# A change to a kernel

A Trainium2 kernel in raw Bass. Each change is traced through the code before it is run; then its result is given, and at the end why.

## The inputs

From the reference program:

~~~python
D_MODEL = 1024
BATCH = 1
SEQ = 512
DEPTH = 2
D_MIX = D_MODEL
DN_HEADS = 4
DN_DK = 128
DN_DV = 128
DN_CONV = 4
DN_CHUNK = 64
DN_WIDTH = DN_HEADS * DN_DV
DN_KEY_WIDTH = DN_HEADS * DN_DK
GLA_HEADS = 4
GLA_DK = 64
GLA_DV = 128
GLA_GATE_RANK = 16
GLA_TAU = 16.0
GLA_CHUNK = 16
GLA_WIDTH = GLA_HEADS * GLA_DV
GLA_KEY_WIDTH = GLA_HEADS * GLA_DK
IN_SIZES = (DN_KEY_WIDTH, DN_KEY_WIDTH, DN_WIDTH,
            DN_WIDTH,
            DN_HEADS, DN_HEADS,
            GLA_KEY_WIDTH, GLA_KEY_WIDTH, GLA_WIDTH,
            GLA_WIDTH,
            GLA_GATE_RANK)
D_IN_PROJ = 3 * 512 + 512 + 4 + 4 + 256 + 256 + 512 + 512 + 16
DEEPNORM_ALPHA = (2.0 * DEPTH) ** 0.25
DEEPNORM_BETA = (8.0 * DEPTH) ** -0.25
NORM_EPS = 1e-6
N_MIXERS = 3
BLOCK = 128
EPS = 1e-6
NEG = -1e30
SB_HEADS = 16
SB_HEAD_DIM = 64
DIL_GROUPS = ((128, 1), (512, 4), (2048, 16))
DIL_HEADS = 8
DIL_HEAD_DIM = 64
N_BUCKETS = 32
BUCKET_MAX_DIST = 2048
MLA_HEADS = 16
MLA_Q_RANK = 384
def setup_inputs(seed=0):
    out = dict(first_inputs(seed))
    for name, value in second_inputs(seed + 1).items():
        if name != "x":
            out[name + "_2"] = value
    return out
def setup_inputs(seed=0):
    import zlib
    import numpy as np
    out = dict(_drawn_inputs(seed))
    spreads = {}
    factors = {'gla_gate_b': 3.691, 'dn_norm_g': 7.785, 'gla_norm_g': 8.0}
    for name, (base, spread) in spreads.items():
        noise = np.random.default_rng([zlib.crc32(name.encode()), seed]).standard_normal(out[name].shape)
        drawn = base * np.exp(spread * noise) if base else spread * noise
        out[name] = __import__('jax').numpy.asarray(drawn.astype(out[name].dtype))
    for name, factor in factors.items():
        out[name] = (out[name] * factor).astype(out[name].dtype)
    return out
~~~

## The kernel

This version passes the check below. Parts that the changes do not touch are left out, as marked.

~~~python
import math
from collections import Counter, namedtuple
from contextlib import ExitStack, contextmanager
import numpy as np
import concourse.bass as bass
from concourse import mybir
F32 = mybir.dt.float32
F32R = mybir.dt.float32r
I32 = mybir.dt.int32
ALU = mybir.AluOpType
ACT = mybir.ActivationFunctionType
AX_X = mybir.AxisListType.X
P = 128
T = 512
D = 1024
KD = D // P
TT = T // P
LAYERS = 2
CHUNK = 2048
NORM_EPS = 1e-6
HEADS = 4
QKV = 12
# ... lines 23 to 25 left out
PROJ_CHUNKS = 14
OUT_CHUNKS = 4
HYBRID_CHUNKS = PROJ_CHUNKS + OUT_CHUNKS
SB_HEADS = 16
SB_CHUNKS = 12
DIL_HEADS = 8
DIL_GROUPS = 3
# ... lines 33 to 50 left out
C_TAP, C_GB, C_DNG, C_GLG, C_LNG, C_LNB, C_ALOG, C_DTB, C_SMALL = np.cumsum(
# ... lines 52 to 64 left out
K_IDENT, K_ONES, K_NEGTRI, K_NEGONES, K_SPREAD = [P * n for n in range(5)]
K_EPS = K_SPREAD + 4 * P
# ... lines 67 to 79 left out
def constants():
# ... lines 81 to 83 left out
    c[:, K_ONES:K_ONES + P] = 1
# ... lines 85 to 94 left out
    for n, s in enumerate(LEVELS):
# ... lines 96 to 113 left out
def phase(nc, *names, landed=()):
# ... lines 115 to 123 left out
    USED[:] = [*sems.values(), *landed]
# ... lines 125 to 130 left out
    for held in HELD:
        held.close()
    USED.clear()
    HELD.clear()
def groups(eng, first, end, total, body):
    if first == 0:
        body(0)
        first = 1
    last = end == total and total > 1
    end -= last
    if end - first == 1:
        body(first)
    elif end > first:
        with eng.Fori(first, end) as i:
# ... lines 145 to 150 stand in the diff
    def __init__(self, k, weights, base, chunks, cols, pieces, inputs, source, ahead, ready=0):
        self.ahead, self.next_landed = ahead, k.next_landed
        self.ready = ready
        self.raw, self.whi, self.wlo = k.raw, k.whi, k.wlo
        self.landed = k.landed
        self.weights, self.base, self.chunks, self.cols = weights, base, chunks, cols
        self.pieces = pieces
        self.inputs, self.source = inputs, source
        self.ahi, self.alo = k.ahi, k.alo
        self.k = k
    def load(self, sp, s, between=None):
        def body(i):
            for u in range(2):
                c = 2 * i + u
                if not static(c) or c - 1 > self.ready:
                    sp.wait_ge(s.split, c - 1 - self.ready)
                elif c - 1 > 0 and self.ready == 0:
                    sp.wait_ge(s.split, c - 1)
                sp.dma_start(self.raw[:, u, 0:self.cols], self.weights[self.base + c]).then_inc(self.landed[u], 16)
# ... lines 170 to 172 left out
        if between is not None:
# ... lines 174 to 177 left out
        if self.ahead is not None:
            weights, index, cols = self.ahead
            for u in range(2):
                sp.wait_ge(s.split, self.chunks - 1 + u - self.ready)
                sp.dma_start(self.raw[:, u, 0:cols], weights[index + u]).then_inc(self.next_landed[u], 16)
    def input_high(self, act, s, first=0, end=None):
        for k in range(first, end or self.inputs):
            act.copy(self.ahi[:, k], self.source[:, k]).then_inc(s.in_hi, 1)
    def high(self, act, s, c, u):
        act.wait_ge(self.landed[u], 8 * (c - u) + 16)
        if not (static(c) and c < 2):
            act.wait_ge(s.made, self.pieces * (c - 1))
        act.copy(self.whi[:, u, 0:self.cols], self.raw[:, u, 0:self.cols]).then_inc(s.high, 1)
    def input_low(self, dve, s, first=0, end=None):
        for k in range(first, end or self.inputs):
            dve.wait_ge(s.in_hi, k + 1)
            dve.tensor_tensor(self.alo[:, k], self.source[:, k], self.ahi[:, k].bitcast(F32),
                              ALU.subtract).then_inc(s.in_lo, 1)
    def low(self, dve, s, c, u):
        dve.wait_ge(s.high, c + 1 - self.ready)
        dve.tensor_tensor(self.wlo[:, u, 0:self.cols], self.raw[:, u, 0:self.cols],
                          self.whi[:, u, 0:self.cols].bitcast(F32), ALU.subtract).then_inc(s.split, 1)
    def split(self, pe, s, c):
        if c >= self.ready:
            pe.wait_ge(s.split, c + 1 - self.ready)
    def next_high(self, act, s):
        act.wait_ge(self.next_landed[0], 16)
        act.wait_ge(s.made, self.pieces * (self.chunks - 1))
        act.copy(self.whi[:, 0], self.raw[:, 0]).then_inc(s.next_high, 1)
    def next_low(self, dve, s):
        dve.wait_ge(s.next_high, 1)
        dve.tensor_tensor(self.wlo[:, 0], self.raw[:, 0], self.whi[:, 0].bitcast(F32), ALU.subtract).then_inc(s.next_low, 1)
    def next_half_high(self, act, s, used, count):
        act.wait_ge(self.next_landed[1], 16)
        act.wait_ge(used, count)
        act.copy(self.whi[:, 1, 0:HALF], self.raw[:, 1, 0:HALF]).then_inc(s.next_high, 1)
    def next_half_low(self, dve, s):
        dve.wait_ge(s.next_high, 2)
        dve.tensor_tensor(self.wlo[:, 1, 0:HALF], self.raw[:, 1, 0:HALF], self.whi[:, 1, 0:HALF].bitcast(F32),
# ... lines 217 to 226 left out
    def feature_tile(self, pe, out, u, block0, blocks, k0, start, stop, split=None):
        for b in range(blocks):
            hi, lo = self.block(u, block0 + b)
            k = k0 + b
            if split is not None:
                pe.wait_ge(split, k + 1)
            pe.matmul(out, hi, self.ahi[:, k], start=start and b == 0, stop=False)
            pe.matmul(out, hi, self.alo[:, k], start=False, stop=False)
            mm = pe.matmul(out, lo, self.ahi[:, k], start=False, stop=stop and b == blocks - 1)
        return mm
# ... lines 237 to 252 left out
        for _ in range(WAKE):
            pe.matmul(self.k.ps[:, 6], self.k.x[:, 0, 0:P], self.k.x[:, 1], start=True, stop=True)
    def products(self, pe, s, i, ps, freed=None, per_tile=1):
# ... lines 256 to 264 left out
    def token_products(self, pe, s, i, ps, tokens=None):
# ... lines 266 to 273 left out
GEMM = ("split", "in_hi", "in_lo", "high", "made", "freed")
# ... lines 275 to 280 left out
        k.landed, k.next_landed = k.next_landed, k.landed
def hybrid_projections(nc, k, layer, h, gla):
    ps, par, con, x = k.ps, h.par, k.con, k.x
    ident, ones, eps = con[:, K_IDENT:K_IDENT + P], con[:, K_ONES:K_ONES + P], con[:, K_EPS:K_EPS + 1]
# ... lines 285 to 289 left out
    with operands(nc, k, KD), ExitStack() as stack, phase(
# ... lines 291 to 294 left out
            landed=k.landed if layer else [*k.landed, *k.x_landed, k.first_params, k.late]) as s:
        y = stack.enter_context(sbuf(nc, "conv", [P, 4, T], F32))
        sq = stack.enter_context(sbuf(nc, "squares", [P, 4, T], F32))
# ... lines 298 to 303 left out
        st = Stream(k, k.w_stream, layer * HYBRID_CHUNKS, PROJ_CHUNKS, CHUNK, 2, KD, x,
                    None, 1 if layer else 0)
# ... lines 306 to 310 left out
        q, kk = h.gqk[:, 0:2], h.gqk[:, 2:4]
# ... lines 312 to 322 left out
        with nc.Block() as block:
# ... lines 324 to 337 left out
            def _(pe):
                def pair(j):
# ... lines 340 to 349 left out
                    cols = slice(t * P, (t + 1) * P)
                    for hd in range(HEADS):
                        rows = slice(64 * (hd % 2), 64 * (hd % 2) + 64)
# ... lines 353 to 457 left out
            def _(act):
# ... lines 459 to 483 left out
                def square(j):
# ... lines 485 to 628 left out
            def _(dve):
# ... lines 630 to 646 left out
                def apart(n):
                    size = LEVELS[n]
                    low, up = (part(bsum, n) for part in (lower, upper))
                    fl, fu = (part(fall[:, n % 2], n) for part in (lower, upper))
                    middle = low[:, :, size - 1:size].to_broadcast([P, T // size, size])
# ... lines 652 to 762 left out
def delta_gates(nc, k, h, a):
    ps, par, con = k.ps, h.par, k.con
    ident, incl = con[:, K_IDENT:K_IDENT + P], k.hcon[:, H_INCL:H_INCL + P]
    q, kk, v = h.qkv[:, 0:4], h.qkv[:, 4:8], h.qkv[:, 8:12]
    with ExitStack() as stack, phase(
# ... lines 768 to 775 left out
        last = sb("to_last", [P, 2, HEADS, TT])
        with nc.Block() as block:
# ... lines 778 to 839 left out
            def _(pe):
# ... lines 841 to 870 left out
                for n in range(2 * TT):
                    cols = slice((n % TT) * P, (n % TT + 1) * P)
# ... lines 873 to 880 left out
def solve(nc, k, layer, h, a):
    ps, con = k.ps, k.con
    ident = con[:, K_IDENT:K_IDENT + P]
    n_levels = len(LEVELS)
    last = n_levels - 1
# ... lines 886 to 888 left out
    with ExitStack() as stack, phase(
# ... lines 890 to 892 left out
        def bank(n):
            return ps[:, n].rearrange("p (h i) -> p h i", h=HEADS)
# ... lines 895 to 906 left out
        with nc.Block() as block:
# ... lines 908 to 972 left out
            def _(act):
                zeros = ps[:, 2:6].rearrange("p b i -> p (b i)")
                act.activation(zeros, k.hcon[:, 0:4 * T], ACT.Copy, scale=0.0).then_inc(s.zero_both, 1)
                for m in range(first_step, steps):
                    n, t = m // TT, m % TT
                    act.wait_ge(s.left, m + 1)
                    if n == last:
                        act.copy(cx[half:, t, :, 0:half], left_bank(t)[half:, :, 0:half]).then_inc(s.left_copy, 1)
                    elif n == mid:
                        act.copy(lower(cx[:, t], n), lower(left_bank(t), n)).then_inc(s.left_copy, 1)
                    else:
                        act.copy(cx[:, t], left_bank(t)).then_inc(s.left_copy, 1)
            @block.vector
            def _(dve):
                def first(t):
                    identity = ident.unsqueeze(1).to_broadcast([P, HEADS, P])
                    dve.wait_ge(s.left, t + 1)
                    dve.tensor_tensor(x[:, t], identity, left_bank(t), ALU.subtract).then_inc(s.inv, 1)
                    dve.tensor_tensor(xt[:, t], identity, ct[:, t], ALU.subtract).then_inc(s.inv_t, 1)
                def update(n, t):
                    dve.wait_ge(s.both, 4 * (n - 1) + t + 1)
                    if n == last:
                        xu, new = xt[0:half, t, :, half:], both_bank(t, 1)[0:half, :, half:]
                    elif n == mid:
                        lo, hi = halves(0)
                        xl = x[hi, t, :, lo]
                        dve.tensor_tensor(xl, xl, both_bank(t, 0)[hi, :, lo], ALU.subtract).then_inc(s.inv, 1)
                        xu = xt[lo, t, :, hi]
                        dve.tensor_tensor(xu, xu, both_bank(t, 1)[lo, :, hi], ALU.subtract)
                        lo, hi = halves(1)
                        xu, new = xt[lo, t, :, hi], both_bank(t, 1)[lo, :, hi]
                    else:
                        xl = lower(x[:, t], n)
                        dve.tensor_tensor(xl, xl, lower(both_bank(t, 0), n), ALU.subtract).then_inc(s.inv, 1)
                        xu, new = upper(xt[:, t], n), upper(both_bank(t, 1), n)
                    dve.tensor_tensor(xu, xu, new, ALU.subtract).then_inc(s.inv_t, 1)
                dve.memset(ps[:, 0:2], 0.0).then_inc(s.zero_left, 1)
                for t in range(TT):
                    first(t)
                for m in range(first_step, steps):
                    update(m // TT, m % TT)
            @block.gpsimd
            def _(pool):
                for n in range(mid):
                    mask = level_mask_of(k.hcon, n).unsqueeze(1).to_broadcast([P, HEADS, P])
                    for t in range(0 if n else COUPLED, TT):
                        if n:
                            pool.wait_ge(s.left, 4 * (n - 1) + t + 1)
                            pool.wait_ge(s.inv_t, t + 1)
                        pool.tensor_tensor(ct[:, t], a.at[:, t], mask, ALU.mult).then_inc(s.coupling, 1)
# ... lines 1023 to 1029 stand in the diff
        copied = lambda mixer: s.gla_out_copy if mixer else s.out_copy
        def bank(n):
            return ps[:, n].rearrange("p (h i) -> p h i", h=HEADS)
        with nc.Block() as block:
            @block.tensor
            def _(pe):
                def gla_adds(t):
                    for hd in range(HEADS):
                        mm = pe.matmul(bank(4 + 2 * (t % 2))[:, hd], gla.k_end[:, t, hd // 2],
                                       h.gv[:, t, hd * P:(hd + 1) * P], start=True, stop=True)
                    mm.then_inc(s.gla_added, 1)
                def gla_outputs(t, heads, last):
                    cols = slice(t * P, (t + 1) * P)
                    for hd in heads:
                        out = bank(5 + 2 * (t % 2))[:, hd]
                        if t:
# ... lines 1046 to 1053 stand in the diff
                    if t:
                        pe.wait_ge(s.state, HEADS * (t - 1) + 1)
                        for hd in range(HEADS):
                            mm = pe.matmul(bank(0)[:, hd], a.kbg[:, hd, cols], st[:, hd], start=True, stop=True)
                        mm.then_inc(s.carried, 1)
                        if t < end:
                            gla_adds(t)
                        pe.wait_ge(s.rest, t)
                    for hd in range(HEADS):
                        mm = pe.matmul(bank(1)[:, hd], a.inv_t[:, t, hd], z[:, hd] if t else a.vb[:, t, hd],
                                       start=True, stop=True)
                    mm.then_inc(s.solved, 1)
# ... lines 1066 to 1072 stand in the diff
                    pe.wait_ge(s.values, t + 1)
                    if t < end:
                        for hd in range(HEADS):
                            mm = pe.matmul(bank(2)[:, hd], a.kdec[:, t, hd], vn[:, hd], start=True, stop=True)
                        mm.then_inc(s.added, 1)
                    if t >= 1:
                        pe.wait_ge(s.out_copy, t)
                    for hd in range(HEADS):
                        if t:
# ... lines 1082 to 1138 stand in the diff
                    act.wait_ge(s.solved, t + 1)
                    if t >= 1:
                        act.wait_ge(s.out, t)
                    act.copy(vn[:], bank(1)).then_inc(s.values, 1)
                    act.wait_ge(s.out, t + 1)
                    act.copy(h.qkv[:, 0:HEADS, t * P:(t + 1) * P], bank(3)).then_inc(s.out_copy, 1)
# ... lines 1145 to 1153 stand in the diff
                    for mixer in range(2):
                        heads, cols = slice(mixer * HEADS, (mixer + 1) * HEADS), slice(t * P, (t + 1) * P)
# ... lines 1156 to 1161 stand in the diff
    o = h.qkv
# ... lines 1163 to 1169 stand in the diff
        inv = stack.enter_context(sbuf(nc, "inverse_norm", [P, 4, T], F32))
# ... lines 1171 to 1177 stand in the diff
            @block.sync
            def _(sp):
                sp.dma_start(before[:], k.x_parked).then_inc(s.residual, 16)
                st.load(sp, s)
            @block.tensor
            def _(pe):
                def sums(mixer):
                    for hd in range(HEADS):
                        mm = pe.matmul(ps[strip(hd), mixer], ones[:, 0:ROW_TILE], squares[HEADS * mixer + hd],
                                       start=True, stop=True)
                    mm.then_inc(s.square_sum, 1)
                def spread(mixer):
                    pe.wait_ge(s.inv_norm, mixer + 1)
                    if mixer:
                        pe.wait_ge(s.gained, HEADS)
                    for hd in range(HEADS):
                        mm = pe.matmul(ps[:, 4 + hd], con[strip(hd), K_FIRST:K_FIRST + P], inv[strip(hd), mixer],
                                       start=True, stop=True)
                    mm.then_inc(s.spread, 1)
# ... lines 1197 to 1227 stand in the diff
                    act.wait_ge(s.inv_ln, mixer + 1)
                    act.activation(inv[:, mixer], inv[:, mixer], ACT.Exp, scale=-0.5).then_inc(s.inv_norm, 1)
                for j in range(KD):
                    act.wait_ge(s.gained, j + 1)
                    st.input_high(act, s, j, j + 1)
                st.high(act, s, 2, 0)
                act.wait_ge(s.middle_sum, 1)
                act.mul(middle, ps[:, 0], 1.0 / (early * P)).then_inc(s.middle, 1)
                st.high(act, s, 3, 1)
                for tile in range(KD):
                    act.wait_ge(s.centred, tile + 1)
                    act.activation(before[:, tile], x[:, tile], ACT.Square).then_inc(s.square, 1)
                    if tile == 5:
                        st.next_high(act, s)
                act.wait_ge(s.rest, 1)
# ... lines 1243 to 1245 left out
                act.activation(rest, rest, ACT.Ln, bias=eps).then_inc(s.deviation_ln, 1)
                act.wait_ge(s.deviation_ln, 1)
                act.activation(k.norm[:, 1], rest, ACT.Exp, scale=-0.5).then_inc(s.deviation, 1)
            @block.gpsimd
            def _(pool):
                pool.wait_ge(s.freed, early)
                pool.tensor_tensor(some, x[:, 0], x[:, 1], ALU.add).then_inc(s.first_sum, 1)
                for tile in range(1, KD - 1):
                    if tile > early:
                        pool.wait_ge(s.centred, tile + 1)
                        if tile > early + 1:
                            pool.wait_ge(s.rest_sum, tile - early - 1)
                        pool.tensor_tensor(rest, rest if tile > early + 1 else x[:, early], x[:, tile], ALU.add) \
                            .then_inc(s.rest_sum, 1)
                    pool.wait_ge(s.square, tile + 1)
                    if tile > 1:
                        pool.wait_ge(s.squares_sum, tile - 1)
                    pool.tensor_tensor(sq, sq if tile > 1 else before[:, 0], before[:, tile], ALU.add) \
                        .then_inc(s.squares_sum, 1)
            @block.vector
            def _(dve):
# ... lines 1267 to 1272 stand in the diff
                        gained(j + 1)
                    st.input_low(dve, s, j, j + 1)
                dve.wait_ge(s.residual, 16)
                for tile in range(early):
                    dve.wait_ge(s.made, tile + 1)
                    dve.scalar_tensor_tensor(x[:, tile], before[:, tile], ALPHA, ps[:, tile],
                                             ALU.mult, ALU.add).then_inc(s.freed, 1)
                st.low(dve, s, 2, 0)
                def shifted(tile):
                    dve.scalar_tensor_tensor(before[:, tile], before[:, tile], ALPHA, middle, ALU.mult, ALU.subtract) \
                        .then_inc(s.shifted, 1)
                def centred(tile):
                    if tile < early:
                        dve.tensor_tensor(x[:, tile], x[:, tile], middle, ALU.subtract).then_inc(s.centred, 1)
                        return
                    dve.wait_ge(s.shifted, tile - early + 1)
                    dve.wait_ge(s.made, tile + 1)
                    dve.tensor_tensor(x[:, tile], before[:, tile], ps[:, tile], ALU.add).then_inc(s.centred, 1)
                def left_over(tile):
                    dve.tensor_tensor(x[:, tile], x[:, tile], k.norm[:, 0], ALU.subtract).then_inc(s.left_over, 1)
                dve.wait_ge(s.freed, early)
                dve.wait_ge(s.middle, 1)
                centred(0)
                centred(1)
                for tile in range(early, KD, 2):
                    shifted(tile)
                    shifted(tile + 1)
                    centred(tile)
                    if tile == early:
                        st.low(dve, s, 3, 1)
                    elif tile == KD - 2:
                        st.next_low(dve, s)
                    centred(tile + 1)
                dve.wait_ge(s.mean, 1)
                dve.wait_ge(s.square, KD)
                left_over(0)
                dve.wait_ge(s.mean_squared, 1)
                dve.wait_ge(s.squares, 1)
                dve.scalar_tensor_tensor(rest, ps[:, 2], 1.0 / D, some, ALU.mult, ALU.subtract).then_inc(s.variance, 1)
                left_over(1)
                left_over(2)
def square_tile(act, s, sq, source, tile, ready):
# ... lines 1315 to 1317 left out
    act.activation(sq[:, tile % 3], source[:, tile], ACT.Square).then_inc(s.square, 1)
def add_squares(eng, s, sq, total, tiles=KD):
    for tile in range(1, tiles):
        eng.wait_ge(s.square, tile + 1)
        if tile > 1:
            eng.wait_ge(s.added, tile - 1)
        eng.tensor_tensor(total[:], total[:] if tile > 1 else sq[:, 0], sq[:, tile % 3], ALU.add).then_inc(s.added, 1)
def total_of_squares(pe, k, s, ready):
    ones = k.con[:, K_ONES:K_ONES + P]
    pe.wait_ge(s.added, KD - 2)
    pe.matmul(k.ps[:, 7], ones, k.total, start=True, stop=False)
    pe.wait_ge(s.square, KD)
    pe.matmul(k.ps[:, 7], ones, k.last_square, start=False, stop=True).then_inc(ready, 1)
def inverse_root(act, k, ready, log_done, done, out=None):
    act.wait_ge(ready, 1)
    act.activation(k.norm[:, 0], k.ps[:, 7], ACT.Ln, bias=k.con[:, K_EPS:K_EPS + 1], scale=1.0 / D).then_inc(log_done, 1)
    act.wait_ge(log_done, 1)
    act.activation(k.norm[:, 0] if out is None else out, k.norm[:, 0], ACT.Exp, scale=-0.5).then_inc(done, 1)
def output_product(nc, k, weights, base, source, out, ahead):
    ps = k.ps
    chunks, per, banks = OUT_CHUNKS, 2, 4
    with operands(nc, k, KD), ExitStack() as stack, phase(
            nc, *GEMM, "square", "added", "out_sum", "inv_ln", "inv_out", "next_high", "next_low", landed=k.landed) as s:
        sq = stack.enter_context(sbuf(nc, "squares", [P, 3, T], F32))
        st = Stream(k, weights, base, chunks, CHUNK, per, KD, source, ahead)
# ... lines 1343 to 1394 left out
def hybrid_layer(nc, k, layer):
    with ExitStack() as stack:
        def sb(name, shape):
            return stack.enter_context(sbuf(nc, name, shape, F32))
        h = named(
            par=k.params[:, layer], w2=k.gate_w2[:, layer],
            qkv=sb("qkv", [P, QKV, T]), gqk=sb("gla_qk", [P, 4, T]),
            gv=sb("gla_v", [P, TT, T]), ba=sb("beta_decay_logits", [P, TT * 8]),
            beta=sb("beta", [P, TT, HEADS]), g=sb("log_decay", [P, TT, HEADS]), gcol=sb("g_column", [P, TT, HEADS]))
        with ExitStack() as inner:
# ... lines 1405 to 1409 left out
            a = named(
# ... lines 1411 to 1413 left out
                elast=sb2("chunk_decay", [P, HEADS, TT]))
            delta_gates(nc, k, h, a)
            solve(nc, k, layer, h, a)
            squares = h.qkv[:, 2 * HEADS:3 * HEADS], h.gqk[:]
# ... lines 1418 to 1436 left out
    ps, x = k.ps, k.x
# ... lines 1438 to 1478 left out
def stick_projections(nc, k, squares, qk, v):
    ps, con, x = k.ps, k.con, k.x
    ones, eps, ident = con[:, K_ONES:K_ONES + P], con[:, K_EPS:K_EPS + 1], con[:, K_IDENT:K_IDENT + P]
# ... lines 1482 to 1484 left out
    def gain(j):
        return k.second[:, C_GAIN + j:C_GAIN + j + 1]
    with operands(nc, k, KD), ExitStack() as stack, phase(
# ... lines 1488 to 1490 left out
        st = Stream(k, k.w_stream, AT_STICK, SB_CHUNKS, CHUNK, 2, KD, x, (k.w_stream, AT_STICK_OUT, CHUNK), 1)
        def bank(tile):
            return ps[:, tile % banks]
        with nc.Block() as block:
# ... lines 1495 to 1498 left out
            def _(pe):
                def freed(tile):
                    last = tile - banks
# ... lines 1502 to 1614 left out
def stick_attention(nc, k, qk, v, out):
    ps, con = k.ps, k.con
# ... lines 1617 to 1620 left out
    with ExitStack() as stack, phase(nc, "z", "capped", "exp", "log", "softplus", "masked", "later", "sums", "weights",
# ... lines 1622 to 1630 left out
        with nc.Block() as block:
            @block.sync
            def _(sp):
                for g, w in enumerate(BIAS_WIDTH):
                    rows = bass.AP(k.bias_rows.tensor, g * DIL_HEADS * 384, [[384, DIL_HEADS], [0, P], [1, w]])
# ... lines 1636 to 1638 left out
            def _(pe):
                def scores(u):
# ... lines 1641 to 1643 left out
                    for y in range(2):
                        rows = slice(64 * y, 64 * y + 64)
# ... lines 1646 to 1732 left out
            def _(pool):
# ... lines 1734 to 1737 left out
                for u in range(n_units + 1):
                    if u < n_units:
# ... lines 1740 to 1745 left out
                        new, old = later[:, (u + 1) % 2], later[:, u % 2]
# ... lines 1747 to 1757 left out
def feed_forward(nc, k, layer, m, ahead):
    ps, con, x = k.ps, k.con, k.x
    ones, eps = con[:, K_ONES:K_ONES + P], con[:, K_EPS:K_EPS + 1]
# ... lines 1761 to 1771 left out
    def gain(which, j):
        at = C_GAIN + (4 * layer + which) * KD + j
        return k.second[:, at:at + 1]
    with operands(nc, k, KD), ExitStack() as stack, phase(
# ... lines 1776 to 1778 left out
            landed=k.landed) as s:
        def sb(name, shape, dtype=F32):
            return stack.enter_context(sbuf(nc, name, shape, dtype))
        ahi, alo, raw, whi, wlo = k.ahi, k.alo, k.raw, k.whi, k.wlo
# ... lines 1783 to 1785 left out
        sq = up.rearrange("p a y t -> p (a y) t")
# ... lines 1787 to 1789 left out
        def load(sp, c):
            if c > 2:
                sp.wait_ge(s.split, c - 2)
            if c >= chunks:
                weights, index, cols = ahead
# ... lines 1795 to 1801 left out
        def high(act, c):
            if c >= chunks:
                return
            if c == 1:
                act.wait_ge(k.landed[1], 16)
                act.copy(whi[:, 1, HALF:], raw[:, 1, HALF:]).then_inc(s.high, 1)
                return
            cols = CHUNK if is_up(c) else down_cols
            act.wait_ge(k.landed[c % 2], 16 * (c // 2 + 1))
            if c >= 2:
                act.wait_ge(s.made, tiles_before(c - 1))
            act.copy(whi[:, c % 2, 0:cols], raw[:, c % 2, 0:cols]).then_inc(s.high, 1)
        def low(dve, c):
            if c >= chunks:
                return
            if c == 1:
                dve.wait_ge(s.high, 1)
                dve.tensor_tensor(wlo[:, 1, HALF:], raw[:, 1, HALF:], whi[:, 1, HALF:].bitcast(F32),
                                  ALU.subtract).then_inc(s.split, 1)
                return
            cols = CHUNK if is_up(c) else down_cols
            dve.wait_ge(s.high, c)
            dve.tensor_tensor(wlo[:, c % 2, 0:cols], raw[:, c % 2, 0:cols], whi[:, c % 2, 0:cols].bitcast(F32),
                              ALU.subtract).then_inc(s.split, 1)
# ... lines 1826 to 1832 left out
        with nc.Block() as block:
# ... lines 1834 to 1838 left out
            def _(pe):
# ... lines 1840 to 1858 left out
                for c in range(2, chunks):
# ... lines 1860 to 1875 left out
                    elif at == DOWN_BLOCKS:
                        pe.wait_ge(s.freed, tiles_before(c) - banks + 2)
                        early = 4
# ... lines 1879 to 2045 left out
def unit_scores(pe, out, q, kk, unit):
    g, t, h0, heads, keys = unit
    for hd in range(h0, h0 + heads):
        rows = slice(64 * (hd % 2), 64 * (hd % 2) + 64)
        at = (hd - h0) // 2 * keys * P
        f = 4 * g + hd // 2
        mm = pe.matmul(out[:, hd % 2, at:at + keys * P], q[rows, f, t * P:(t + 1) * P],
                       kk[rows, f, (t + 1 - keys) * P:(t + 1) * P], start=True, stop=True)
    return mm
def unit_biases(tables, scores, unit):
    g, t, h0, heads, keys = unit
# ... lines 2057 to 2061 left out
def unit_exp(act, scores, top, total, unit, hd):
    g, t, h0, heads, keys = unit
# ... lines 2064 to 2066 left out
def dilated_projections(nc, k, m, inv, squares, q, kk, v, tables, sc, top, total):
    ps, con, x = k.ps, k.con, k.x
    ones, eps, ident = con[:, K_ONES:K_ONES + P], con[:, K_EPS:K_EPS + 1], con[:, K_IDENT:K_IDENT + P]
# ... lines 2070 to 2072 left out
    def gain(which, j):
# ... lines 2074 to 2079 left out
    with operands(nc, k, KD), ExitStack() as stack, phase(
# ... lines 2081 to 2084 left out
        st = Stream(k, k.w_stream, AT_DILATED, DIL_CHUNKS, CHUNK, 2, KD, x, (k.w_stream, AT_DILATED_OUT, CHUNK), 1)
        def bank(tile):
            return ps[:, tile % banks]
        with nc.Block() as block:
# ... lines 2089 to 2106 left out
            def _(pe):
                def freed(tile):
                    last = tile - banks
# ... lines 2110 to 2185 left out
            def _(dve):
# ... lines 2187 to 2225 left out
                for n, unit in enumerate(units):
                    dst, tab = unit_biases(tables, sc[:, n], unit)
                    g, t, h0, heads, keys = unit
# ... lines 2229 to 2251 left out
def dilated_scores(nc, k, q, kk, v, tables, num, stats, early, top, total):
    ps, con = k.ps, k.con
# ... lines 2254 to 2260 left out
        first, low, den, e, prod = w.first, w.low, w.den, w.e, w.prod
        rest = stats[:, TT:].rearrange("p (g t) y h -> p g t y h", g=2)
# ... lines 2263 to 2380 left out
    ps, con = k.ps, k.con
    ident = con[:, K_IDENT:K_IDENT + P]
    spread = con[:, K_SPREAD:K_SPREAD + 4 * P].rearrange("p (c n) -> p c n", c=4)
# ... lines 2384 to 2393 left out
        sq = sb("squares", [P, 3, T])
        st = Stream(k, k.w_stream, AT_DILATED_OUT, DIL_OUT_CHUNKS, CHUNK, 4, TT, ps, ahead)
        def bank(tile):
            return (tile + TT) % (2 * TT)
# ... lines 2398 to 2501 left out
def start(nc, k, x_t, w_stream, layer_params, gate_w2, second_params, rel_bias, bucket_onehot, consts):
# ... lines 2503 to 2505 left out
    k.bias_rows = nc.dram_tensor("bias_rows", (DIL_GROUPS, DIL_HEADS, 384), F32, kind="Internal").ap()
# ... lines 2507 to 2509 left out
        rows = k.first_rows
# ... lines 2511 to 2540 left out
def program(nc, x_t, w_stream, w_down, layer_params, gate_w2, second_params, rel_bias, bucket_onehot, consts, out_t):
# ... lines 2542 to 2544 left out
    with ExitStack() as stack:
# ... lines 2546 to 2548 left out
        k.w_stream, k.w_down = w_stream, w_down
        k.con, k.x, k.raw = sb("constants", [P, N_SHARED]), sb("residual", [P, KD, T]), sb("weights_raw", [P, 2, CHUNK])
        k.second = sb("second_parameters", [P, N_SECOND])
        k.whi = stack.enter_context(sbuf(nc, "weights_high", [P, 2, CHUNK], F32R))
        k.wlo = stack.enter_context(sbuf(nc, "weights_low", [P, 2, CHUNK], F32R))
        k.norm = sb("mean_and_inverse", [P, 2, T])
        k.ps = stack.enter_context(nc.psum_tensor("psum", [P, 8, T], F32))
        k.landed, k.next_landed = [[stack.enter_context(nc.semaphore(f"weights_landed_{n}_{u}")) for u in range(2)]
                                   for n in range(2)]
        k.late = stack.enter_context(nc.semaphore("late_loaded"))
        k.first_params = stack.enter_context(nc.semaphore("first_parameters_loaded"))
        k.x_landed = [stack.enter_context(nc.semaphore(f"x_landed_{u}")) for u in range(2)]
# ... lines 2561 to 2589 left out
        qkv, z, ba, gqk, gv, gz, gr = (w[:, a:b] for a, b in zip(at[:-1], at[1:]))
# ... lines 2591 to 2624 left out
~~~

## The check

Each version is built for the chip and then run in the instruction-level simulator with its race detector on. The run must end, and the outputs must be finite and agree with the reference within bounds. A version can fail by a data race, a semaphore race, a deadlock, NaN or inf, wrong values, a read of memory that it has not written, or a refusal by the build. The simulator fills memory that was never written with NaN and refuses most reads of bytes that still belong to an earlier tile. The race detector takes semaphore waits and drains, with what follows from them, as order. Queue order serves between TensorE's matmuls and transposes, except in the row-tile case below; on another engine it does not order a compute instruction's write after an earlier compute instruction's read, whatever the distance. It also counts as data races, when nothing orders them, two engines on one PSUM bank and 32-partition quadrant, reads included; two matmuls from different row tiles of one tiling mode into one bank and quadrant; and two Pool instructions in which different Q7 cores both read or both write the same 16 partitions, the cores being counted from each operand's start partition. A wait on an engine's compute instruction covers its earlier compute instructions. Most reads of SBUF or PSUM bytes last written under another tensor's name are refused, padding included.

## Change 1, to the kernel above

~~~diff
--- before.py
+++ after.py
@@ -145,6 +145,9 @@
             body(i)
     if last:
         body(total - 1)
+def idle_products(pe, k, bank, count):
+    for _ in range(count):
+        pe.matmul(k.ps[:, bank], k.con[:, K_ONES:K_ONES + P], k.con[:, 0:T], start=True, stop=True)
 def static(i):
     return isinstance(i, int)
 class Stream:
@@ -1023,7 +1026,7 @@
 def scans(nc, k, h, a, gla, squares):
     ps = k.ps
     with ExitStack() as stack, phase(nc, "zero", "carried", "rest", "solved", "values", "out", "out_copy", "added", "state",
-                                     "gla_out", "gla_out_copy", "gla_added", "gla_state", "squared", "high", "split", "gated") as s:
+                                     "gla_out", "gla_out_copy", "gla_added", "gla_state", "squared", "high", "split", "gated", "gla_early") as s:
         z, vn, gst = [a.at[:, n] for n in range(1, TT)]
         states = [a.at[:, 0], stack.enter_context(sbuf(nc, "state_of_odd_chunks", [P, HEADS, P], F32))]
         end = TT - 1
@@ -1046,8 +1049,7 @@
                             pe.matmul(out, gst[:, hd], gla.q_sum[:, hd // 2, cols], start=True, stop=False)
                         mm = pe.matmul(out, h.gv[:, t, hd * P:(hd + 1) * P], gla.scores[:, t, 2 * (hd % 2) + hd // 2],
                                        start=t == 0, stop=True)
-                    if last:
-                        mm.then_inc(s.gla_out, 1)
+                    mm.then_inc(s.gla_out if last else s.gla_early, 1)
                 for t in range(TT):
                     cols = slice(t * P, (t + 1) * P)
                     st = states[t % 2]
@@ -1066,7 +1068,7 @@
                     if t == 0:
                         gla_adds(t)
                     else:
-                        pe.wait_ge(s.gla_state, 2 + HEADS * (t - 1))
+                        pe.wait_ge(s.gla_state, HEADS * t - 2)
                     if t >= 2:
                         pe.wait_ge(s.gla_out_copy, t - 1)
                     gla_outputs(t, (0, 1), False)
@@ -1082,57 +1084,64 @@
                             pe.matmul(bank(3)[:, hd], st[:, hd], a.qg[:, hd, cols], start=True, stop=False)
                         mm = pe.matmul(bank(3)[:, hd], vn[:, hd], a.attn[:, t, hd], start=t == 0, stop=True)
                     mm.then_inc(s.out, 1)
+                    if t > 1:
+                        pe.wait_ge(s.gla_state, 2 + HEADS * (t - 1))
                     gla_outputs(t, (2, 3), True)
             @block.vector
             def _(dve):
                 def split_low(u):
                     dve.wait_ge(s.high, u + 1)
                     dve.tensor_tensor(k.wlo[:, u], k.raw[:, u], k.whi[:, u].bitcast(F32), ALU.subtract).then_inc(s.split, 1)
-                def gated(t):
-                    for mixer, gain in enumerate((C_DNG, C_GLG)):
-                        heads, cols = slice(mixer * HEADS, (mixer + 1) * HEADS), slice(t * P, (t + 1) * P)
-                        dve.wait_ge(copied(mixer), t + 1)
-                        dve.scalar_tensor_tensor(k.x[:, heads, cols], h.qkv[:, heads, cols], h.par[:, gain:gain + 1],
-                                                 k.x[:, heads, cols], ALU.mult, ALU.mult).then_inc(s.gated, 1)
-                dve.memset(gst[:], 0.0).then_inc(s.zero, 1)
-                for t in range(TT):
-                    if t:
-                        dve.wait_ge(s.carried, t)
-                        dve.tensor_tensor(z[:], a.vb[:, t], bank(0), ALU.subtract).then_inc(s.rest, 1)
-                        if t < end:
-                            split_low(t - 1)
-                        gated(t - 1)
-                    if t == end:
-                        for mixer in range(2):
-                            heads, cols = slice(mixer * HEADS, (mixer + 1) * HEADS), slice(t * P, (t + 1) * P)
-                            dve.wait_ge(copied(mixer), t + 1)
-                            dve.tensor_tensor(squares[mixer][:, :, cols], h.qkv[:, heads, cols], h.qkv[:, heads, cols],
-                                              ALU.mult).then_inc(s.squared, 1)
-                        gated(t)
-                        break
+                def rest(t):
+                    dve.wait_ge(s.carried, t)
+                    dve.tensor_tensor(z[:], a.vb[:, t], bank(0), ALU.subtract).then_inc(s.rest, 1)
+                def state(t):
                     old, new = states[t % 2], states[(t + 1) % 2]
                     dve.wait_ge(s.added, t + 1)
                     if t == 0:
                         dve.tensor_copy(new[:], bank(2)).then_inc(s.state, 1)
-                    else:
-                        dve.wait_ge(s.out, t)
-                        for hd in range(HEADS):
-                            dve.scalar_tensor_tensor(new[:, hd], old[:, hd], a.elast[:, hd, t:t + 1], bank(2)[:, hd],
-                                                     ALU.mult, ALU.add).then_inc(s.state, 1)
-                    dve.wait_ge(s.gla_added, t + 1)
-                    if t == 0:
-                        dve.wait_ge(s.zero, 1)
-                        for y in range(2):
-                            rows = slice(64 * y, 64 * y + 64)
-                            dve.tensor_copy(gst.rearrange("p (f y) i -> p y f i", y=2)[rows, y],
-                                            bank(4).rearrange("p (f y) i -> p y f i", y=2)[rows, y]).then_inc(s.gla_state, 1)
-                        continue
-                    dve.wait_ge(s.gla_out, t + 1)
+                        return
+                    dve.wait_ge(s.out, t)
                     for hd in range(HEADS):
+                        dve.scalar_tensor_tensor(new[:, hd], old[:, hd], a.elast[:, hd, t:t + 1], bank(2)[:, hd],
+                                                 ALU.mult, ALU.add).then_inc(s.state, 1)
+                def gla_state(t, heads):
+                    for hd in heads:
                         rows = slice(64 * (hd % 2), 64 * (hd % 2) + 64)
                         dve.scalar_tensor_tensor(gst[rows, hd], gst[rows, hd], gla.f_last[rows, hd // 2, t:t + 1],
                                                  bank(4 + 2 * (t % 2))[rows, hd], ALU.mult, ALU.add) \
                             .then_inc(s.gla_state, 1)
+                dve.memset(gst[:], 0.0).then_inc(s.zero, 1)
+                state(0)
+                dve.wait_ge(s.gla_added, 1)
+                dve.wait_ge(s.zero, 1)
+                for y in range(2):
+                    rows = slice(64 * y, 64 * y + 64)
+                    dve.tensor_copy(gst.rearrange("p (f y) i -> p y f i", y=2)[rows, y],
+                                    bank(4).rearrange("p (f y) i -> p y f i", y=2)[rows, y]).then_inc(s.gla_state, 1)
+                for t in range(1, end):
+                    rest(t)
+                    if t > 1:
+                        gla_state(t - 1, (2, 3))
+                    gate_outputs(dve, s, k, h, t - 1, (0,), copied)
+                    dve.wait_ge(s.gla_added, t + 1)
+                    dve.wait_ge(s.gla_early, t)
+                    gla_state(t, (0, 1))
+                    state(t)
+                    if t == 1:
+                        split_low(0)
+                    else:
+                        gate_outputs(dve, s, k, h, t - 2, (1,), copied)
+                        gate_outputs(dve, s, k, h, t - 1, (1,), copied)
+                    dve.wait_ge(s.gla_out, t + 1)
+                rest(end)
+                gla_state(end - 1, (2, 3))
+                gate_outputs(dve, s, k, h, end - 1, (0, 1), copied)
+                for mixer in range(2):
+                    heads, cols = slice(mixer * HEADS, (mixer + 1) * HEADS), slice(end * P, (end + 1) * P)
+                    dve.wait_ge(copied(mixer), end + 1)
+                    dve.tensor_tensor(squares[mixer][:, :, cols], h.qkv[:, heads, cols], h.qkv[:, heads, cols],
+                                      ALU.mult).then_inc(s.squared, 1)
             @block.scalar
             def _(act):
                 for t in range(TT):
@@ -1145,9 +1154,9 @@
                     act.wait_ge(s.gla_out, t + 1)
                     act.copy(h.qkv[:, HEADS:2 * HEADS, t * P:(t + 1) * P], bank(5 + 2 * (t % 2))) \
                         .then_inc(s.gla_out_copy, 1)
-                    if t < 2:
-                        act.wait_ge(k.landed[t], 16)
-                        act.copy(k.whi[:, t], k.raw[:, t]).then_inc(s.high, 1)
+                    if t == 0:
+                        act.wait_ge(k.landed[0], 16)
+                        act.copy(k.whi[:, 0], k.raw[:, 0]).then_inc(s.high, 1)
             @block.gpsimd
             def _(pool):
                 for t in range(end):
@@ -1156,6 +1165,14 @@
                         pool.wait_ge(copied(mixer), t + 1)
                         pool.tensor_tensor(squares[mixer][:, :, cols], h.qkv[:, heads, cols], h.qkv[:, heads, cols],
                                            ALU.mult).then_inc(s.squared, 1)
+def gate_outputs(dve, s, k, h, t, mixers, copied=None):
+    for mixer in mixers:
+        gain = C_GLG if mixer else C_DNG
+        heads, cols = slice(mixer * HEADS, (mixer + 1) * HEADS), slice(t * P, (t + 1) * P)
+        if copied is not None:
+            dve.wait_ge(copied(mixer), t + 1)
+        dve.scalar_tensor_tensor(k.x[:, heads, cols], h.qkv[:, heads, cols], h.par[:, gain:gain + 1],
+                                 k.x[:, heads, cols], ALU.mult, ALU.mult).then_inc(s.gated, 1)
 def norms_and_output(nc, k, layer, h, squares):
     ps, con, par, x = k.ps, k.con, h.par, k.x
     ones, eps = con[:, K_ONES:K_ONES + P], con[:, K_EPS:K_EPS + 1]
@@ -1163,7 +1180,7 @@
     together = KD - 3
     steps = [(c, kk) for kk in range(together) for c in range(2)] + [(c, kk) for c in range(2) for kk in range(together, KD)]
     with operands(nc, k, KD), ExitStack() as stack, phase(
-            nc, *GEMM, "residual", "square_sum", "inv_ln", "inv_norm", "spread", "gained", "first_sum", "middle_sum", "middle", "shifted", "left_over", "centred", "square",
+            nc, *GEMM, "residual", "square_sum", "inv_ln", "inv_norm", "spread", "gained", "gated", "first_sum", "middle_sum", "middle", "shifted", "left_over", "centred", "square",
             "rest_sum", "squares_sum", "rest", "squares", "mean", "mean_squared", "variance", "deviation_ln", "deviation",
             "next_high", "next_low", landed=k.landed) as s:
         before = stack.enter_context(sbuf(nc, "residual_back", [P, KD, T], F32))
@@ -1171,7 +1188,7 @@
         early = 2
         some, rest, sq, middle = [inv[:, n] for n in range(4)]
         st = Stream(k, k.w_stream, layer * HYBRID_CHUNKS + PROJ_CHUNKS, OUT_CHUNKS, CHUNK, 2, KD, o,
-                    (k.w_stream, (layer + 1) * HYBRID_CHUNKS, CHUNK), 2)
+                    (k.w_stream, (layer + 1) * HYBRID_CHUNKS, CHUNK), 1)
         def strip(hd):
             return slice(ROW_TILE * hd, ROW_TILE * (hd + 1))
         with nc.Block() as block:
@@ -1197,31 +1214,38 @@
                 sums(0)
                 sums(1)
                 spread(0)
+                idle_products(pe, k, 3, 2)
                 for c, kk in steps:
                     if c == 0:
                         pe.wait_ge(s.in_lo, kk + 1)
+                    elif kk == 0:
+                        st.split(pe, s, 1)
                     for n in range(2):
                         mm = st.feature_tile(pe, ps[:, 2 * c + n], c, KD * n + kk, 1, kk, kk == 0, kk == KD - 1)
                         if kk == KD - 1:
                             mm.then_inc(s.made, 1)
-                    if (c, kk) == (1, 2):
+                    if (c, kk) == (1, 0):
                         spread(1)
                 pe.wait_ge(s.first_sum, 1)
                 pe.matmul(ps[:, 0], ones, some, start=True, stop=True).then_inc(s.middle_sum, 1)
                 for c in range(2, OUT_CHUNKS):
                     st.split(pe, s, c)
                     for n in range(2):
-                        st.feature_tile(pe, ps[:, 2 * c + n], c % 2, KD * n, KD, 0, True, True).then_inc(s.made, 1)
-                pe.wait_ge(s.rest_sum, KD - early - 2)
-                pe.matmul(ps[:, 1], ones, rest, start=True, stop=False)
-                pe.wait_ge(s.squares_sum, KD - 2)
-                pe.matmul(ps[:, 2], ones, sq, start=True, stop=False)
+                        for kk in range(KD):
+                            mm = st.feature_tile(pe, ps[:, 2 * c + n], c % 2, KD * n + kk, 1, kk, kk == 0, kk == KD - 1)
+                            if (2 * c + n, kk) == (KD - 1, KD - 2):
+                                pe.wait_ge(s.rest_sum, KD - early - 2)
+                                pe.matmul(ps[:, 1], ones, rest, start=True, stop=False)
+                                pe.wait_ge(s.squares_sum, KD - 2)
+                                pe.matmul(ps[:, 2], ones, sq, start=True, stop=False)
+                        mm.then_inc(s.made, 1)
                 pe.wait_ge(s.centred, KD)
                 pe.matmul(ps[:, 1], ones, x[:, KD - 1], start=False, stop=True).then_inc(s.rest, 1)
                 pe.wait_ge(s.square, KD)
                 pe.matmul(ps[:, 2], ones, before[:, KD - 1], start=False, stop=True).then_inc(s.squares, 1)
             @block.scalar
             def _(act):
+                st.high(act, s, 1, 1)
                 for mixer in range(2):
                     act.wait_ge(s.square_sum, mixer + 1)
                     act.activation(inv[:, mixer], ps[:, mixer], ACT.Ln, bias=eps, scale=1.0 / P).then_inc(s.inv_ln, 1)
@@ -1267,6 +1291,9 @@
                 def gained(j):
                     dve.wait_ge(s.spread, j // HEADS + 1)
                     dve.tensor_tensor(o[:, j], x[:, j], ps[:, 4 + j % HEADS], ALU.mult).then_inc(s.gained, 1)
+                gate_outputs(dve, s, k, h, TT - 1, (0, 1))
+                st.low(dve, s, 1, 1)
+                dve.wait_ge(s.gated, 2)
                 gained(0)
                 for j in range(KD):
                     if j + 1 < KD:
~~~

### Trace

1. Hunks in order.
 - New helper `idle_products` (constants into a named PSUM bank).
 - `scans` gains semaphore `gla_early`.
 - `gla_outputs` now increments `gla_out` or `gla_early` on every call.
 - The PE wait before heads (0, 1) is rewritten, and a second `gla_state` wait is added before heads (2, 3).
 - The vector program of `scans` is rebuilt from `rest`, `state`, `gla_state` and `gate_outputs`. Only `split_low(0)` stays, and chunk 3 is gated later.
 - ACT splits only weight chunk 0.
 - `gate_outputs` becomes a function.
 - `norms_and_output` gains `gated`, uses `ready` 1, adds idle products on bank 3, moves `spread(1)`, interleaves the bank 1 and 2 sums with the last tile, adds `st.high(act, s, 1, 1)` and `st.low(dve, s, 1, 1)`, and gates chunk 3.

2. PE wait rewrite. `HEADS * t - 2` gives 2, 6, 10 for t = 1, 2, 3. The old `2 + HEADS * (t - 1)` gives 2, 6, 10 as well, so the values are identical. The later wait `if t > 1` repeats 6 and 10 and adds nothing.

3. Could these waits deadlock? DVE `gla_state` increments are 2 at t = 0 (two copies), 4 after `gla_state(1, (0, 1))`, and 6 after `gla_state(1, (2, 3))`. The last runs in iteration 2 behind `rest(2)`, which needs `carried` 2. PE issues that matmul group at t = 2 before its wait for 6. At t = 3, `rest(3)` needs `carried` 3, which PE issues before its wait for 10; then `gla_state(2, (2, 3))` makes 10. PE at t = 2 needs `state` 1 + 4·1 = 5 by t = 3 and `state` 1 at t = 2; `state(0)` gives 1, `state(1)` brings 5. No cycle.

4. `gla_early` counting. PE calls `gla_outputs(t, (0, 1), False)` once per t, so the value is 1 after chunk 0, 2 after chunk 1, 3 after chunk 2, 4 after chunk 3. DVE waits `dve.wait_ge(s.gla_early, t)`: 1 at t = 1, 2 at t = 2. The wait therefore covers chunk t - 1's early outputs. Which read does the following write have to stay behind?

5. `gla_state(t, (0, 1))` writes `gst[rows, hd]` for hd 0 and 1 in place. `gla_outputs(t, (0, 1), False)` with t nonzero reads `gst[:, hd]` for the same heads as the stationary operand of `pe.matmul(out, gst[:, hd], ...)`. At t = 1 the PE sequence is: wait `state` 1, `carried` 1, `gla_adds(1)` (`gla_added` 2), wait `rest` 1, solve, wait `gla_state` 2, outputs of heads 0 and 1 (`gla_early` 2). The read must see the state before chunk 1.

6. Is the write at t = 1 ordered after that read by anything else? DVE passes `carried` 1, `out_copy` 1 in `gate_outputs(..., 0, (0,), copied)`, `gla_added` 2 and `gla_early` 1.
 - `carried` 1 and `gla_added` 2 are attached to matmuls issued before the output matmuls.
 - `out_copy` 1 follows `out` 1 of chunk 0.
 - `gla_early` 1 is chunk 0's.
 None of the four follows the chunk 1 reads of `gst`. The old code had `dve.wait_ge(s.gla_out, t + 1)` there, and it now stands after the write, at the end of the iteration.

7. The same at t = 2: `gla_early` 2, `gla_added` 3, `carried` 2 and `out_copy` 2 all precede the chunk 2 output matmuls. The `gla_out` 2 wait at the end of iteration 1 covers only chunk 1. The PE wait on `gla_state` 6 orders those reads after the earlier writes, but not ahead of the write that follows. The hole occurs twice per layer. The engines run unsynchronised except by semaphores, as the Trainium skill's overview states, so DVE can write head 0 or 1 while PE loads it.

8. Heads (2, 3): `gla_state(1, (2, 3))` runs after `gla_out` 2 at the end of iteration 1, which covers chunk 1's late outputs. That part closes. Bank 4 + 2·(t % 2) is refilled by `gla_adds(2)` on bank 4 after the t = 1 wait for `gla_state` 2; that also closes.

9. State `z`: `rest(2)` overwrites `z` after `carried` 2, a PE instruction issued behind the chunk 1 solve, and matmuls complete in program order. Closed.

10. Weights in `norms_and_output`: with `ready` 1, `high` 1 comes from chunk 1, `low` waits 1, and `split(1)` waits 1. Chunk 2 gives 2, chunk 3 gives 3; the ahead loads wait for 2 and 3. The loader waits on `split` 1 before overwriting `raw[:, 1]` with chunk 3, and `raw[:, 0]` was split in the preceding phase. Part of the loader and of `phase` is left out. The printed counts agree.

11. Gating: mixer 0 covers chunks 0, 1, 2 and mixer 1 covers 0, 1 (at t = 2) and 2; chunk 3 is gated in the next phase, followed by `gated` 2 before `gained(0)` overwrites `o`. Complete.

12. `idle_products` writes bank 3, which no other engine reads before PE overwrites it with a start matmul. `spread(1)` after step (1, 0) needs `gained` 4 and `split` 1, both produced by DVE without needing later PE work. The sums placed inside tile 7 need `rest_sum` 4 and `squares_sum` 6, which need only tiles up to 6 (`made` 7). No cycle, and banks 1 and 2 were last read by tiles 1 and 2.

13. Weighing: deadlock, refusal and unwritten reads find no support. The missing order of step 6 exists on every schedule, since no chain links the chunk t read of `gst` to the chunk t write. Wrong values would need the write to win in time, while the race detector objects to the missing order itself. The expected first failure is a data race on `gst`, heads 0 and 1, between TensorE's read and VectorE's write.

Verdict before the run: it fails with a data race (chance of passing: 4 in 100).

### Result

The version failed with a data race.

~~~text
RaceCondition: Single-core race (core 0)
READ(a_transposed_1) without proper synchronization with prior op WRITE(a_transposed_1) which is DVE instruction #225, but this READ is only synchronized with DVE instructions through #224.
Prior Instruction I-3071 : DVE TensorCopy wait:S[zero_5]>=1 out=[dt.float32@a_transposed_1_set+1536:[[2048, 64], [256, 2], [1, 128]]] in=[dt.float32@psum_set+2048:[[4096, 64], [256, 2], [1, 128]]]  update:S[gla_state_5]++1
Current Instruction I-3079 : DVE TensorScalarPtr wait:S[gla_early_5]>=1 out=[dt.float32@a_transposed_1_set+1536:[[2048, 64], [1, 128]]] in=[dt.float32@a_transposed_1_set+1536:[[2048, 64], [1, 128]], dt.float32@f_last_1_set+1:[[8, 64], [1, 1]], dt.float32@psum_set+3072:[[4096, 64], [1, 128]]] op0=AluOpType.mult reverse0=False op1=AluOpType.add reverse1=False apply_transpose=False is_tensor_scalar_addr=False is_scalar_tensor_tensor=True is_tensor_tensor_scan=False negate_second_output=False  update:S[gla_state_5]++1
~~~

## Trying a fix

The message names a pair other than step 6's, at the same wait. I-3071, DVE's TensorCopy for y = 0, writes `gst` heads 0 and 2 on rows 0 to 63 and raises `gla_state`. I-3079, `gla_state(1, (0, 1))` at head 0, reads those bytes at offset 1536 after `gla_early` 1. That count belongs to chunk 0's products, which precede the copy's counted completion, so DVE instruction #225 is uncovered. The old wait on `gla_out` covered it through PE's wait for `gla_state` 2; moving the update ahead of it set the race off. A repair must order both the copies and PE's chunk t reads of heads 0 and 1 before the update. `gla_early` at t + 1 does both; a wait on `gla_state` alone would leave step 6's race.

~~~diff
--- before.py
+++ after.py
@@ -1126,5 +1126,5 @@
                     gate_outputs(dve, s, k, h, t - 1, (0,), copied)
                     dve.wait_ge(s.gla_added, t + 1)
-                    dve.wait_ge(s.gla_early, t)
+                    dve.wait_ge(s.gla_early, t + 1)
                     gla_state(t, (0, 1))
                     state(t)
~~~

PE raises `gla_early` to t + 1 only after waiting for `gla_state` 2 or 6, so the earlier writes and chunk t's reads are covered. The new risk is a cycle, but those outputs need `rest` t, older `gla_state` counts and ACT's copies, all supplied without `state(t)`. Heads 2 and 3 stay behind `gla_out`. The counts in `norms_and_output` agree; a fault in its interleaved sums or left-out lines remains possible but looks unlikely. Chance of passing: 87 in 100.

The patched version passed the check.

The run confirms that `gla_early` at t + 1 removes the reported race and that no other shows in the simulator; the patched version was not run on a chip. It cures the fault. It gives up the overlap with chunk t's reads of heads 0 and 1.

## Why change 1 failed

On VectorE, queue order alone does not make an earlier write visible to a later read; a wait that follows the write, or a drain, must stand between. That is the check's rule.

The Trainium skill's overview calls unsynchronised access across engines a real hazard, so step 6's pair can do harm on a chip. The reported pair alone has DVE instructions between, and its VectorE page measured one as enough to remove staleness.

The trace in hindsight. The forecast was right. Steps 4 to 6 decided it: `gla_early` t covers only chunk t - 1. The pair expected in step 13, "TensorE's read and VectorE's write", is not the one reported; the trace never examined DVE's read-back of its own write. The TensorE pair is a further hole at the same wait, and the patched version closes it too.
Step 3 is false: "`state` 1 + 4·1 = 5 by t = 3 and `state` 1 at t = 2". `HEADS * (t - 1) + 1` gives 1, 5, 9, so 5 is needed at t = 2 and 9 at t = 3. There is still no deadlock, and the patched version ran to its end.
Step 10 leaned partly on left-out loader and `phase` lines. The failing run settled the missing order at t = 1 only.

To carry over. When an in-place state update is moved ahead of the wait it stood behind, check that the waits or drains still ahead of it order it after both the other engine's read of the old state and the same engine's own earlier write of it.
